# A change to a kernel

A Trainium2 kernel in raw Bass. Each change is traced through the code before it is run; then its result is given, and at the end why.

## The inputs

From the reference program:

~~~python
D_MODEL = 1024
BATCH = 1
SEQ = 1024
DEPTH = 1
HEAD_DIM_A = 128
KV_HEADS_A = 4
DILATED_GROUPS = ((128, 1), (512, 4), (2048, 16))
N_GROUPS_A = len(DILATED_GROUPS)
Q_HEADS_A = KV_HEADS_A * N_GROUPS_A
ROPE_THETA = 10000.0
GLA_HEADS = 4
GLA_DK = D_MODEL // 2 // GLA_HEADS
GLA_DV = D_MODEL // GLA_HEADS
GLA_LOWRANK = 16
GLA_GATE_TEMP = 16.0
GLA_CHUNK = 64
D_FF = -(-8 * D_MODEL // (3 * 256)) * 256
EPS = 1e-6
W_QA = Q_HEADS_A * HEAD_DIM_A
W_KA = KV_HEADS_A * HEAD_DIM_A
W_VA = KV_HEADS_A * HEAD_DIM_A
W_QB = GLA_HEADS * GLA_DK
W_KB = GLA_HEADS * GLA_DK
W_VB = GLA_HEADS * GLA_DV
W_RB = GLA_HEADS * GLA_DV
IN_SPLITS = (W_QA, W_KA, W_VA, W_QB, W_KB, W_VB, W_RB, GLA_LOWRANK, D_MODEL, D_MODEL)
D_IN = sum(IN_SPLITS)
D_OUT_A = W_VA
D_OUT_B = W_VB
kernel_name = "hybrid_dilated_attn_gla_swiglu"
_drawn_inputs = setup_inputs
def setup_inputs(seed: int = 0) -> dict:
    key = jax.random.key(seed)
    ks = jax.random.split(key, 20)
    f32 = jnp.float32
    def nrm(k, shape, scale):
        return jax.random.normal(k, shape, f32) * scale
    L = DEPTH
    return {
        "x": jax.random.normal(ks[0], (BATCH, SEQ, D_MODEL), f32),
        "positions": jax.random.randint(ks[1], (BATCH, 1), 0, 4096, dtype=jnp.int32)
                     + jnp.arange(SEQ, dtype=jnp.int32)[None, :],
        "norm1": 1.0 + nrm(ks[2], (L, D_MODEL), 0.05),
        "w_in": nrm(ks[3], (L, D_MODEL, D_IN), D_MODEL ** -0.5),
        "qn_a": 1.0 + nrm(ks[4], (L, HEAD_DIM_A), 0.05),
        "kn_a": 1.0 + nrm(ks[5], (L, HEAD_DIM_A), 0.05),
        "w_a_up": nrm(ks[6], (L, GLA_LOWRANK, W_KB), GLA_LOWRANK ** -0.5),
        "b_a": nrm(ks[7], (L, W_KB), 0.1),
        "gn_b": 1.0 + nrm(ks[8], (L, GLA_DV), 0.05),
        "w_proj_a": nrm(ks[9], (L, D_OUT_A, D_MODEL), D_OUT_A ** -0.5),
        "w_proj_b": nrm(ks[10], (L, D_OUT_B, D_MODEL), D_OUT_B ** -0.5),
        "w_out": nrm(ks[11], (L, D_MODEL, D_MODEL), 0.5 * D_MODEL ** -0.5),
        "norm2": 1.0 + nrm(ks[12], (L, D_MODEL), 0.05),
        "w_ffn_gate": nrm(ks[13], (L, D_MODEL, D_FF), D_MODEL ** -0.5),
        "w_ffn_up": nrm(ks[14], (L, D_MODEL, D_FF), D_MODEL ** -0.5),
        "w_ffn_down": nrm(ks[15], (L, D_FF, D_MODEL), 0.5 * D_FF ** -0.5),
    }
def setup_inputs(seed=0):
    import zlib
    import numpy as np
    out = dict(_drawn_inputs(seed))
    spreads = {}
    factors = {'norm1': 3.051,
     'qn_a': 8.0,
     'kn_a': 8.0,
     'w_a_up': 3.306,
     'b_a': 7.563,
     'gn_b': 7.083,
     'norm2': 2.828}
    for name, (base, spread) in spreads.items():
        noise = np.random.default_rng([zlib.crc32(name.encode()), seed]).standard_normal(out[name].shape)
        drawn = base * np.exp(spread * noise) if base else spread * noise
        out[name] = __import__('jax').numpy.asarray(drawn.astype(out[name].dtype))
    for name, factor in factors.items():
        out[name] = (out[name] * factor).astype(out[name].dtype)
    return out
~~~

## The kernel

This version passes the check below. Parts that the changes do not touch are left out, as marked.

~~~python
from contextlib import ExitStack
import concourse.bass as bass
from concourse import mybir
F32 = mybir.dt.float32
F32R = mybir.dt.float32r
I32 = mybir.dt.int32
ALU = mybir.AluOpType
ACT = mybir.ActivationFunctionType
AX = mybir.AxisListType
P = 128
HALF = 512
NEG = -1.0e30
# ... lines 13 to 18 left out
def decoder_layer(nc, x_d, pos_d, norm1_d, w_in_d, qn_d, kn_d, w_up_d, b_a_d, gn_d, w_pa_d, w_pb_d,
                  w_out_d, norm2_d, w_fg_d, w_fu_d, w_fd_d, inv_freq_d, out_d):
    S, D = x_d.shape[1], x_d.shape[2]
    NT = S // P
    NK = D // P
    FF = w_fg_d.shape[2]
    LR = w_up_d.shape[1]
    H = 4
    NG = 3
    DV = gn_d.shape[1]
# ... lines 29 to 38 left out
    EPS = 1e-6
    TEMP = 16.0
    assert S == 1024 and D == 1024 and DV == 256 and C_G + 2 * D == w_in_d.shape[2]
    TV, TA, TB, TC = 4, 8, 6, 6
    A0, B0, C0 = TV, TV + H * TA, TV + H * (TA + TB)
    RB0, RC0 = B0 // 4, B0 // 4 + H * TB // 3
    E0 = 2 * TV + 8 * H
    NC_IT = D // (2 * P)
# ... lines 47 to 82 left out
    act_hi = sb("act_hi", [P, NK, S], F32R)
    act_lo = sb("act_lo", [P, NK, S], F32R)
# ... lines 85 to 90 left out
    elast = small[:, 56:64]
    ost = small[:, 64:88].rearrange("p (a c) -> p a c", a=3)
    b_a_h = small[:, 88:89]
    mhalf = small[:, 48:56]
    with ExitStack() as mem:
# ... lines 96 to 101 left out
        state = sb("state", [P, 2, DV])
# ... lines 103 to 105 left out
        vtok = sb("vtok", [P, NT, DV])
        att = sb("att", [P, NT, P])
        khat = sb("khat", [P, NT, P])
        qh = sb("qh", [P, S])
# ... lines 110 to 122 left out
    with ExitStack() as mem:
        sb = on(mem)
        sb("to_oa", [P, to_tail + 4 * S])
        oa_hi = sb("oa_hi", [P, H, S], F32R)
        oa_lo = sb("oa_lo", [P, H, S], F32R)
# ... lines 128 to 199 left out
    with ExitStack() as mem:
# ... lines 201 to 208 left out
        ps = sb("ps", [P, 2, 2, HALF])
# ... lines 210 to 224 left out
    bank = [ctx.enter_context(nc.psum_tensor(f"bank{i}", [P, HALF], F32)) for i in range(5)]
    lvl_ps = ctx.enter_context(nc.psum_tensor("lvl_ps", [P, 2, HALF], F32))
    bank7 = ctx.enter_context(nc.psum_tensor("bank7", [P, HALF], F32))
    banks = [*(b[:, :] for b in bank), lvl_ps[:, 0, :], lvl_ps[:, 1, :], bank7[:, :]]
# ... lines 229 to 231 left out
    ok_ps = banks[7]
# ... lines 233 to 235 left out
    hi_done, lo_done = sem("hi_done"), sem("lo_done")
# ... lines 237 to 248 left out
    st_ready, st_evac = sem("st_ready"), sem("st_evac")
# ... lines 250 to 263 left out
    l_ready, l_mask, att_done = sem("l_ready"), sem("l_mask"), sem("att_done")
    kh_ready, kh_evac = sem("kh_ready"), sem("kh_evac")
    kv_ready, state_done = sem("kv_ready"), sem("state_done")
    o_sq, o_var, o_rstd, obn_done = sem("o_sq"), sem("o_var"), sem("o_rstd"), sem("obn_done")
    obt_ready, obt_evac, ob_gated, ob_out = sem("obt_ready"), sem("obt_evac"), sem("ob_gated"), sem("ob_out")
    stage_in = [sem(f"stage_in{i}") for i in range(4)]
    stage_hi, stage_lo = sem("stage_hi"), sem("stage_lo")
# ... lines 271 to 274 left out
    mix_ready, mix_step, y_done, yhi_done, ylo_done = (sem(n) for n in
                                                       ("mix_ready", "mix_step", "y_done", "yhi_done", "ylo_done"))
# ... lines 277 to 283 left out
    y_out = [sem(f"y_out{i}") for i in range(3)]
    sq_out = sem("sq_out")
    rd_in = [sem(f"rd_in{i}") for i in range(8)]
    dprod, d_evac, out_pool = sem("dprod"), sem("d_evac"), sem("out_pool")
    dx_in = [sem(f"dx_in{i}") for i in range(4)]
    MT = [(it, k) for it in range(NC_IT) for k in range(TC if it < 2 else 4)]
# ... lines 290 to 297 stand in the diff
    A_NEED = {0: 8, 1: 8, 2: 14, 3: 16, 4: 18, 5: 20, 6: 22}
    F0 = 2 * NK
    Y0 = G0 = 4 * NC_IT
    W0 = 7 * NPAIR
    SP0, SD0 = 0, 10
# ... lines 303 to 307 left out
    def alone(eng):
        eng.sem_inc(passed, 1)
    def store_stats(eng, h):
        eng.wait_ge(stat_sbd, h + 1)
        alone(eng)
        eng.dma_start(stat_d[bass.ds(h, 1)].rearrange("a u q -> (a u) q"), stat_sb[:, :]).then_inc(stat_out, 16)
    def load_stats(eng, h):
        sd = stat_d[bass.ds(h, 1)].rearrange("a u q -> (a u) q")
        eng.wait_ge(stat_out, 16 * h + 16)
        alone(eng)
        eng.wait_ge(c_wgt, 3 * h)
        alone(eng)
# ... lines 320 to 329 left out
    def store_weights(eng, h):
        eng.wait_ge(c_wgt, 3 * h + 3)
        alone(eng)
        eng.dma_start(wgt_d[bass.ds(h, 1)].rearrange("a g c t -> c (a g) t"), e8[:, :, :]).then_inc(wgt_out, 16)
    def load_weights(eng, h):
        eng.wait_ge(wgt_out, 16 * h + 16)
        alone(eng)
        eng.wait_ge(oa_out, 16 * h)
        alone(eng)
# ... lines 339 to 362 left out
    def rest_ps(c):
        return banks[4] if c % 2 else banks[7]
# ... lines 365 to 409 left out
    SETS = (XS, XS, YS, XS, YS, XS, XS)
# ... lines 411 to 450 left out
        for xh in range(2):
# ... lines 452 to 608 left out
    def _(pool):
# ... lines 610 to 692 left out
        def pool_head(h, tail):
# ... lines 694 to 716 left out
            last = ["o0", "o1", "o2", "o3"]
# ... lines 718 to 801 left out
        def ffn_pool(i, last=False):
# ... lines 803 to 837 left out
    def _(act):
        def hi_tile(k, turn, width=1024):
            act.wait_ge(raw_in[slot_of(k)], 16 * turn)
            act.copy(w_hi[:, slot_of(k), 0:width], w_raw[:, slot_of(k), 0:width]).then_inc(hi_done, 1)
# ... lines 842 to 910 left out
        def act_head_a(h, behind):
# ... lines 912 to 915 left out
            for s in range(16):
# ... lines 917 to 943 left out
                for j in UNITS_AT.get(s, []):
                    if 2 <= j < NB + 2:
# ... lines 946 to 951 left out
                        else:
                            lo = P if (b == 0 or b >= 4) else 0
# ... lines 954 to 956 left out
                for j in EXP_AT.get(s, []):
                    if j < NB:
                        act.wait_ge(neg_max, NB * h + j + 1)
                        for i in range(2):
                            g, _, prev = unit(j, i)
                            lo = 0 if prev else P
# ... lines 963 to 976 left out
        act.wait_ge(gate_out[0], 16 * (2 * NK + 4))
        act.wait_ge(gate_out[1], 16 * (2 * NK + 4))
        leave_phase(act)
        enter_phase(act, 2)
        def act_head(h, tail):
# ... lines 982 to 996 left out
            def act_e(p):
# ... lines 998 to 1001 left out
                t = qh[:, 2 * P * p:2 * P * p + 2 * P]
                if tail:
                    act.wait_ge(kv_ready, 8 * (h - 1) + 2 * p + 2)
                act.activation(t, bcum[:, 2 * P * p:2 * P * p + 2 * P], ACT.Exp,
                               scale=1.0 / TEMP).then_inc(e_done, 1)
                if tail:
                    act.wait_ge(state_done, 8 * (h - 1) + 2 * p + 2)
                act.activation(elast[:, 2 * p:2 * p + 2], bcum[:, 2 * P * p + P - 1:2 * P * p + 2 * P:P],
                               ACT.Exp, scale=1.0 / TEMP).then_inc(el_done, 1)
            for s in range(2 * TB):
                k, xh = s // 2, s % 2
                if xh == 0:
                    act.wait_ge(st_ready, base + 2 * k)
                    for n in HI_B.get(k, []):
                        hi_tile(n, RB0 + 2 * h + n // 3 + 1)
                act.wait_ge(st_ready, base + s + 1)
                if k == 0:
                    act.wait_ge(l_ready, 8 * h)
                    act.copy(kf[:, HALF * xh:HALF * xh + HALF], banks[xh]).then_inc(st_evac, 1)
                elif k == 1:
                    act.mul(qf[:, HALF * xh:HALF * xh + HALF], banks[xh], SCALE).then_inc(st_evac, 1)
                else:
                    if not tail and s == 8:
                        act.wait_ge(oa_out, 16 * H)
                    if s < 8:
                        if s == 4:
                            act.wait_ge(kv_ready, 8 * h)
                            if not tail:
                                act.wait_ge(wgt_out, 16 * H)
                        act.copy(vtok[:, 2 * (s - 4):2 * (s - 4) + 2, :],
                                 banks[xh].rearrange("p (c d) -> p c d", d=DV)).then_inc(st_evac, 1)
# ... lines 1033 to 1038 stand in the diff
                    elif kind == "l":
                        act.wait_ge(kh_ready, 8 * h + j + 1)
                        act.wait_ge(kv_ready, 8 * h)
                        act.copy(khat[:, j, :], s_ps[:, P * (j % 4):P * (j % 4) + P]).then_inc(kh_evac, 1)
                    else:
# ... lines 1044 to 1058 stand in the diff
            act.wait_ge(o_sq, n)
            act.activation(osq[:, :], ps[:, 0:DV], ACT.Square,
                           accum_out=ost[:, 0, j:j + 1]).then_inc(o_sq, 1)
        def act_normed(h, j, ps):
            act.wait_ge(o_rstd, 8 * h + j + 1)
            act.wait_ge(obt_ready, 8 * h + (j - 1 if j >= 2 else 0))
            act.activation(obn[:, j % 2, :], ps[:, 0:DV], ACT.Copy,
                           scale=ost[:, 2, j:j + 1]).then_inc(obn_done, 1)
        def act_m(h, j):
            act_square(h, j, ok_ps)
            act_normed(h, j, ok_ps)
        def act_t(h, j):
            act.wait_ge(obt_ready, 8 * h + j + 1)
# ... lines 1072 to 1084 stand in the diff
                act.wait_ge(stage_in[i % 4], 16 * (i // 4 + 1))
                src = stage[:, i % 4, :]
            else:
                act.wait_ge(ob_gated, 4 * (H - 1) + 2 * (i - N_ST) + 2)
                src = ob_t[:, i - N_ST, :]
            dst = oa_hi[:, i, :] if i < H else act_hi[:, i - H, :]
            act.copy(dst, src).then_inc(stage_hi, 1)
        def sigmoid(i, w):
# ... lines 1093 to 1119 stand in the diff
            f, xh = w // 2, w % 2
            act.wait_ge(y_done, 4 * it + w + 1)
            if it >= 2:
                act.wait_ge(down_ready, 16 * (it - 1))
            act.copy(y_hi[xh][:, 2 * (it % 2) + f, :], gl[:, xh, 0, :]).then_inc(yhi_done, 1)
        for n, (it, k) in enumerate(MT):
            if n:
                used(n - 1)
                if n + 2 < N_MT:
                    hi_tile((n + 2) % 3, RC0 + (n + 2) // 3 + 1)
            if n == N_MT - 1:
                for kt in range(4):
                    m = N_MT + kt
                    act.wait_ge(raw_in[m % 3], 16 * (RC0 + m // 3 + 1))
                    act.copy(wout[:, kt, 0, :], w_raw[:, m % 3, :]).then_inc(hi_done, 1)
            if k < 4:
                sigmoid(it, k)
            if k in (1, 3):
                hi_y(it, k - 1)
                hi_y(it, k)
# ... lines 1140 to 1142 left out
        def turned(tt):
            cols = slice(P * (tt % 4), P * (tt % 4) + P)
            for kh, b in enumerate(turn_banks(tt)):
                f = ((f11, f12), (f21, f22))[tt // 4][kh]
                act.wait_ge(nt_ready, F0 + 2 * tt + kh + 1)
                act.copy(f[:, :, cols], banks[b].rearrange("p (kt n) -> p kt n", n=P)).then_inc(nt_hi, 1)
# ... lines 1149 to 1183 left out
        act.wait_ge(lo_done, C0 + N_MT + 4)
# ... lines 1185 to 1247 left out
        def pair_act(p, e, i, last=False):
# ... lines 1249 to 1315 left out
    def _(dve):
        def lo_tile(n, k, width=1024):
            dve.wait_ge(hi_done, n + 1)
            dve.tensor_tensor(w_lo[:, slot_of(k), 0:width], w_raw[:, slot_of(k), 0:width],
                              w_hi[:, slot_of(k), 0:width].bitcast(F32), ALU.subtract).then_inc(lo_done, 1)
# ... lines 1321 to 1431 left out
        def dve_head_a(h, behind):
# ... lines 1433 to 1467 left out
            def dve_unit(j):
                if j < NB:
# ... lines 1470 to 1473 left out
                    for i in range(2):
                        g, n, prev = unit(j, i)
                        lo = 0 if prev else P
# ... lines 1477 to 1511 left out
        def dve_head(h, tail):
            def dve_z(xh):
# ... lines 1514 to 1517 left out
                dve.tensor_scalar(zm[:, :], o_ps, b_a_h[:, 0:1], 0.0, ALU.add, ALU.min).then_inc(z_min, 1)
# ... lines 1519 to 1523 left out
                for c in range(4):
                    cols = slice(HALF * xh + P * c, HALF * xh + P * c + P)
                    dve.tensor_tensor_scan(bcum[:, cols], zm[:, P * c:P * c + P], za[:, P * c:P * c + P], 0.0,
                                           ALU.add, ALU.subtract).then_inc(b_done, 1)
            def dve_f(p):
                cols = slice(2 * P * p, 2 * P * p + 2 * P)
                if p == 0:
                    dve.wait_ge(st_evac, E0 + 2 * TB * h + 3)
                if p == 2:
                    dve.wait_ge(st_evac, E0 + 2 * TB * h + 4)
                dve.wait_ge(kh_ready, 8 * h + (2 * (p - 1) if p >= 2 else 0))
                for lv in range(7):
                    m = 64 >> lv
                    dve.wait_ge(e_done, 36 * h + 9 * p + lv + 1)
                    fv, ev, kv, qv = (t.rearrange("p (n two m) -> p n two m", two=2, m=m) for t in
                                      (fbuf[:, p % 2, lv, :], dbuf[:, lv, :], kf[:, cols], qf[:, cols]))
                    dve.tensor_tensor(fv[:, :, 0, :], kv[:, :, 0, :], ev[:, :, 0, :], ALU.mult)
                    dve.tensor_tensor(fv[:, :, 1, :], qv[:, :, 1, :], ev[:, :, 1, :], ALU.mult).then_inc(f_done, 1)
                dve.wait_ge(e_done, 36 * h + 9 * p + 8)
                dve.tensor_tensor(fbuf[:, p % 2, 7, :], kf[:, cols], dbuf[:, 7, :], ALU.mult).then_inc(f_done, 1)
                dve.wait_ge(e_done, 36 * h + 9 * p + 9)
                t = qh[:, cols]
                dve.tensor_tensor(t, qf[:, cols], t, ALU.mult).then_inc(f_done, 1)
            def dve_l(c):
                n = 8 * h + c
                dve.wait_ge(l_ready, n + 1)
                dve.wait_ge(att_done, n)
                for b in range(2):
                    dve.tensor_tensor(lvm[:, 4 * b:4 * b + 4, :],
                                      lvl_ps[:, b, :].rearrange("p (l t) -> p l t", t=P),
                                      gmask[:, 4 * b:4 * b + 4, :], ALU.mult).then_inc(l_mask, 1)
                dve.wait_ge(l_mask, 2 * n + 2)
                if c == 0:
                    dve.wait_ge(kv_ready, 8 * h)
                dve.tensor_reduce(att[:, c, :], lvm[:, :, :].rearrange("p l t -> p t l"), AX.X,
                                  ALU.add).then_inc(att_done, 1)
            for s in range(2 * TB):
                k, xh = s // 2, s % 2
                if xh == 0:
                    for n in HI_B.get(k, []):
                        lo_tile(B0 + TB * h + n, n)
                for kind, j, jh in jobs_b(s, h, tail):
                    if kind == "z":
                        dve_z(j)
                    elif kind == "l":
                        if not tail and j == 0:
                            dve.wait_ge(pool_const, 8 + 24)
                        dve_l(j)
                    elif kind == "m":
                        dve_m(jh, j, ok_ps)
                if s in F_AFTER:
                    dve_f(F_AFTER[s])
                if tail and s == 4:
                    dve_gate(h - 1)
                if not tail and s == 0:
                    merge_diffs(H - 1)
                if not tail and s == 1:
                    merge_norm(H - 1)
                if not tail and s == 3:
                    merge_mul(H - 1, 0)
                if not tail and s == 4:
# ... lines 1585 to 1601 stand in the diff
            dve.wait_ge(g_done, h + 1)
            for j in range(4):
                e, xh = j // 2, j % 2
                dve.wait_ge(obt_evac, 8 * h + 4 * xh + 4)
                t = ob_t[:, e, HALF * xh:HALF * xh + HALF]
                dve.scalar_tensor_tensor(out=t, in0=t, scalar=gn[:, e:e + 1],
                                         in1=g_t[:, e, HALF * xh:HALF * xh + HALF], op0=ALU.mult,
                                         op1=ALU.mult).then_inc(ob_gated, 1)
        dve_head(0, False)
        with dve.Fori(1, H) as h:
            dve_head(h, True)
        def split_lo(i):
            dve.wait_ge(stage_hi, i + 1)
            src = stage[:, i % 4, :] if i < N_ST else ob_t[:, i - N_ST, :]
# ... lines 1616 to 1641 stand in the diff
            kt = 2 * (it % 2) + f
            dve.tensor_tensor(y_lo[xh][:, kt, :], a, y_hi[xh][:, kt, :].bitcast(F32), ALU.subtract).then_inc(ylo_done, 1)
        def down_add(base, d):
            tt, nh = d // 2, d % 2
            dve.wait_ge(down_ready, base + d + 1)
            t = xk[:, tt, HALF * nh:HALF * nh + HALF]
# ... lines 1648 to 1651 left out
            dve.tensor_tensor(t, banks[4 + d % 4], t, ALU.add).then_inc(acc_done, 1)
        for n, (it, k) in enumerate(MT):
            if n and k != 4 and n + 2 < N_MT:
                lo_tile(C0 + n + 2, (n + 2) % 3)
            if n == N_MT - 1:
                for kt in range(4):
                    m = N_MT + kt
                    dve.wait_ge(hi_done, C0 + m + 1)
                    dve.tensor_tensor(wout[:, kt, 1, :], w_raw[:, m % 3, :], wout[:, kt, 0, :].bitcast(F32),
                                      ALU.subtract).then_inc(lo_done, 1)
            if k in (1, 3):
                merge(it, k - 1)
                merge(it, k)
            if k == 4:
                for d in range(16):
                    if d == 4:
                        lo_tile(C0 + n + 2, (n + 2) % 3)
                    down_add(16 * it, d)
        def normed2(tt):
# ... lines 1671 to 1675 left out
            dve.scalar_tensor_tensor(out=xn[:, :], in0=xk[:, tt, :], scalar=rstd[:, tt:tt + 1], in1=grow[:, :],
                                     op0=ALU.mult, op1=ALU.mult).then_inc(xn_done, 1)
# ... lines 1678 to 1683 left out
        def s1_sum(tt):
# ... lines 1685 to 1687 left out
            dve.tensor_tensor(s1f[:, :, :], f21[:, :, cols], f22[:, :, cols], ALU.add).then_inc(sum_dve, 1)
# ... lines 1689 to 1705 left out
        def w_lo_gu(p, e, j, last=False):
            dve.wait_ge(whi_done, W0 if last else wn(p, j))
# ... lines 1708 to 1712 left out
            lo, hi = (t[:, w_slot(p, j), :].rearrange("p (kt n) -> p kt n", n=P) for t in (wq_lo, wq_hi))
            dve.tensor_tensor(lo, src, hi.bitcast(F32), ALU.subtract).then_inc(wlo_done, 1)
# ... lines 1715 to 1824 left out
        def pair_dve(p, e, i, last=False):
# ... lines 1826 to 1873 left out
            dve.tensor_tensor(out(2), ab(e == 0, 5), q0, ALU.add).then_inc(evac, 1)
# ... lines 1875 to 1909 left out
        with dve.Fori(1, NF_IT - 1) as i:
# ... lines 1911 to 1914 left out
        pair_dve(2 * ND + 1, 1, ND, last=True)
        dve.wait_ge(prod, done(NPAIR - 1, 6))
        dve.wait_ge(sum_pool, SP0 + 4 * ND)
        dve.tensor_tensor(yq(3), ab(False, 6), p1b[:, 1, :], ALU.add).then_inc(evac, 1)
        def d_out(q, m):
            dve.wait_ge(dprod, 4 * q + m + 1)
            x, y = banks[XS[m]], banks[YS[m]]
            if q == 1:
                dve.wait_ge(dx_in[0], 16)
                dve.tensor_tensor(pd[:, 1, m, :], x, xq[:, 0, m, :], ALU.add).then_inc(d_evac, 1)
            elif q == 2:
                dve.wait_ge(p1_done, NPAIR + m + 1)
                dve.tensor_tensor(pd[:, 2, m, :], y, pd[:, 0, m, :], ALU.add).then_inc(d_evac, 1)
            elif q == 3:
                dve.wait_ge(out_pool, 16)
                dve.tensor_tensor(pd[:, 1, m, :], x, pd[:, 0, m, :], ALU.add).then_inc(d_evac, 1)
            elif q == 4:
                dve.wait_ge(ym_done, YM0 + 4 + m + 1)
                dve.tensor_tensor(pd[:, 1, m, :], y, pd[:, 1, m, :], ALU.add).then_inc(d_evac, 1)
            elif q == 5:
                dve.wait_ge(ym_done, YM0 + m + 1)
                dve.tensor_tensor(pd[:, 2, m, :], x, pd[:, 2, m, :], ALU.add).then_inc(d_evac, 1)
            else:
                dve.wait_ge(ym_done, YM0 + 8 + m + 1)
                dve.tensor_tensor(pd[:, 0, m, :], x, pd[:, 0, m, :], ALU.add).then_inc(d_evac, 1)
# ... lines 1940 to 1946 left out
        for m in range(4):
            d_out(6, m)
    @block.tensor
    def _(pe):
        def three(ps, lhs_hi, lhs_lo, rhs_hi, rhs_lo, first, last, onto=False):
# ... lines 1952 to 1961 stand in the diff
                mm = three(ps, w_hi[:, slot, cols], w_lo[:, slot, cols],
                           hi[:, kt, t], lo[:, kt, t], kt == 0, kt == kts - 1)
            return mm
        def four(ps, j):
            tiles, c0, n = QK[j]
            for i, tt in enumerate(tiles):
                o = ps[:, P * n * i:P * n * i + P * n].rearrange("p (c d) -> p c d", d=P)
                toks = slice(P * tt, P * tt + P)
                for kt in range(NK):
                    cols = slice(P * kt, P * kt + P)
                    mm = three(o, act_hi[:, kt, toks], act_lo[:, kt, toks],
                               w_hi[:, c0:c0 + n, cols], w_lo[:, c0:c0 + n, cols], kt == 0, kt == NK - 1)
            return mm
        def turn_x(g):
            xh, kt = g // NK, g % NK
# ... lines 1977 to 1979 left out
            for i in range(4):
                mm = pe.transpose(turn_bank(g)[:, P * i:P * i + P],
                                  xin[:, 4 * xh + i, P * kt:P * kt + P], ident[:, :])
            mm.then_inc(nt_ready, 1)
# ... lines 1984 to 1986 left out
        for j in range(8):
            if j < 2:
                pe.wait_ge(lo_done, 2 * j + 2)
                pe.wait_ge(nt_lo, 8)
            if j >= 3:
                pe.wait_ge(st_evac, j - 2)
            four(banks[j % 3], j).then_inc(st_ready, 1)
# ... lines 1994 to 1996 left out
            if j == 3:
                pe.wait_ge(ab_lo_done, 1)
                pe.wait_ge(nt_lo, 16)
                for xh in range(2):
                    t = slice(HALF * xh, HALF * xh + HALF)
                    for kt in range(NK):
                        pe.matmul(banks[3 + xh][0:2 * LR, :], ab_w[:, kt, :], act_hi[:, kt, t], start=(kt == 0),
                                  stop=False)
                        mm = pe.matmul(banks[3 + xh][0:2 * LR, :], ab_w[:, kt, :], act_lo[:, kt, t], start=False,
                                       stop=(kt == NK - 1))
                    mm.then_inc(ab_ready, 1)
# ... lines 2008 to 2010 left out
        def pe_head_a(h, behind):
            def pe_s(b):
# ... lines 2013 to 2020 left out
                for i in range(2):
# ... lines 2022 to 2031 left out
                    mm = pe.matmul(o if prev else o[:, P:], q, kk, start=True, stop=True)
                mm.then_inc(s_ready, 1)
            def pe_t(b):
                pe.wait_ge(p_done, NU * h + 2 * b + 2)
                if b == 0:
                    pe.wait_ge(stat_sbd, h)
                pe.wait_ge(pt_evac, NB * h + b)
                for i in range(2):
                    _, _, prev = unit(b, i)
                    for kb in range(0 if prev else 1, 2):
                        at = P * (2 * i + kb)
                        mm = pe.transpose(pt_ps[:, at:at + P], sm[:, b % 3, i, P * kb:P * kb + P], ident[:, :])
                mm.then_inc(pt_ready, 1)
            def pe_pv(b):
# ... lines 2046 to 2049 left out
                for i in range(2):
# ... lines 2051 to 2055 left out
                    mm = pe.matmul(o, vt[:, u, :], pt[:, b % 2, i, 1, :], start=not prev, stop=True)
                mm.then_inc(pv_ready, 1)
            for s in range(16):
# ... lines 2059 to 2068 left out
                else:
                    pe.wait_ge(st_evac, 2 * TV + 8 * h + (6 if s == 15 else s - 10))
                if s < 8:
                    four(bank_a(s), s).then_inc(st_ready, 1)
                else:
                    stream(bank_a(s), s // 2 - 4, act_hi, act_lo, s % 2, slot=s // 2 - 4).then_inc(st_ready, 1)
                if 2 <= s < 10:
# ... lines 2076 to 2078 left out
                    for i in range(4):
                        mm = pe.transpose(banks[6][:, P * i:P * i + P], rot[:, j % 2, i, :], ident[:, :])
                    mm.then_inc(t2_ready, 1)
# ... lines 2082 to 2096 left out
        def v_stream(ps, j):
            for i in range(2):
                toks = slice(P * (2 * j + i), P * (2 * j + i) + P)
                o = ps[:, DV * i:DV * i + DV].rearrange("p (e d) -> p e d", d=P)
                for kt in range(NK):
                    cols = slice(P * kt, P * kt + P)
                    mm = three(o, act_hi[:, kt, toks], act_lo[:, kt, toks],
                               w_hi[:, 0:3:2, cols], w_lo[:, 0:3:2, cols], kt == 0, kt == NK - 1)
            return mm
        def pe_head(h, tail):
            base = E0 + 2 * TB * h
            if not tail:
# ... lines 2109 to 2119 left out
            def pe_l(c):
# ... lines 2121 to 2123 left out
                if c % 4 == 0:
                    pe.wait_ge(st_evac, base + 3 + c // 4)
# ... lines 2126 to 2133 left out
                pe.transpose(s_ps[:, P * (c % 4):P * (c % 4) + P], fbuf[:, p % 2, 7, cols], ident[:, :]
                             ).then_inc(kh_ready, 1)
            for s in range(2 * TB):
                k, xh = s // 2, s % 2
                if xh == 0 and k != 3:
                    pe.wait_ge(lo_done, B0 + TB * h + (4 if k == 2 else k + 1))
                pe.wait_ge(st_evac, base + (s - 1 if tail or s else 0))
                if 4 <= s < 8:
                    v_stream(banks[xh], s - 4).then_inc(st_ready, 1)
                else:
                    stream(banks[xh], k, act_hi, act_lo, xh).then_inc(st_ready, 1)
                if s in after_a:
                    pe.wait_ge(*after_a[s])
                if not tail and s == 4:
                    pe.wait_ge(t2_evac, 8 * H)
                for kind, j, jh in jobs_b(s, h, tail):
                    if kind == "z":
                        pe_z(j)
                    elif kind == "l":
                        pe_l(j)
                    else:
                        (pe_m if kind == "m" else pe_t)(jh, j)
        def pe_m(h, c, ps=ok_ps, other=0):
            n = 8 * h + c
            p, cols = c // 2, slice(P * (c % 2), P * (c % 2) + P)
            pe.wait_ge(att_done, n + 1)
            pe.wait_ge(kh_evac, n + 1)
            pe.wait_ge(st_evac, E0 + 2 * TB * h + 5 + c // 2)
            pe.wait_ge(obn_done, n - other)
            pe.wait_ge(state_done, n)
            pe.matmul(ps[:, 0:DV], att[:, c, :], vtok[:, c, :], start=True, stop=(c == 0))
            if c:
                pe.matmul(ps[:, 0:DV], qh[:, P * c:P * c + P], state[:, c % 2, :], start=False, stop=True)
            pe.matmul(ps[:, DV:2 * DV], khat[:, c, :], vtok[:, c, :], start=True, stop=True
                      ).then_inc(kv_ready, 1)
        def pe_t(h, c):
            pe.wait_ge(obn_done, 8 * h + c + 1)
            pe.wait_ge(obt_evac, 8 * h + c)
            for e in range(2):
                mm = pe.transpose(bank3[:, P * e:P * e + P], obn[:, c % 2, P * e:P * e + P], ident[:, :])
            mm.then_inc(obt_ready, 1)
        pe_head(0, False)
        with pe.Fori(1, H) as h:
            pe_head(h, True)
# ... lines 2178 to 2206 stand in the diff
                tt, nh = d // 2, d % 2
# ... lines 2208 to 2213 stand in the diff
                    ky, sl = 2 * (it % 2) + kt, (n_of[(it, 4)] + kt) % 3
                    mm = three(banks[4 + d % 4], y_hi[tt // 4][:, ky, cols], y_lo[tt // 4][:, ky, cols],
                               w_hi[:, sl, out], w_lo[:, sl, out], kt == 0, kt == 1)
                mm.then_inc(down_ready, 1)
        def turn(tt):
            pe.wait_ge(xn_done, NT + tt + 1)
            for kh, b in enumerate(turn_banks(tt)):
                for i in range(4):
                    mm = pe.transpose(banks[b][:, P * i:P * i + P],
                                      xn[:, HALF * kh + P * i:HALF * kh + P * i + P], ident[:, :])
# ... lines 2224 to 2231 stand in the diff
            tt, nh = d // 2, d % 2
            if d % 8 == 0:
                pe.wait_ge(ylo_done, 4 * (NC_IT - 1) + 3 + d // 8)
            pe.wait_ge(acc_done, J0 + (d - 3 if d >= 4 else 0))
            cols = slice(P * (tt % 4), P * (tt % 4) + P)
            out = slice(HALF * nh, HALF * nh + HALF)
            for kt in range(4):
                if d == 0:
                    pe.wait_ge(lo_done, C0 + N_MT + kt + 1)
                mm = three(banks[4 + d % 4], y_hi[tt // 4][:, kt, cols], y_lo[tt // 4][:, kt, cols],
                           wout[:, kt, 0, out], wout[:, kt, 1, out], kt == 0, kt == 3)
            mm.then_inc(down_ready, 1)
            if d >= 4 and d % 2 == 0:
                if d == 4:
                    pe.wait_ge(y_done, 4 * NC_IT)
# ... lines 2247 to 2249 left out
        def product(p, e, j, start=False):
# ... lines 2251 to 2254 left out
            for kt in range(4):
                w, sl = slice(P * kt, P * kt + P), w_slot(p, j)
                mm = three(ps_, wq_hi[:, sl, w], wq_lo[:, sl, w], cav(j, 0, kt), cav(j, 1, kt),
                           j in (0, 2, 3) and kt == 0, kt == 3, onto=j not in (0, 2, 3))
            return mm
        def pair_pe(p, e, i):
            pe.wait_ge(sig_done if e == 0 else y_done, G0 + i)
# ... lines 2262 to 2299 left out
        for n in range(NSTEP):
            q, kt = n // FK, n % FK
            pe.wait_ge(wlo_done, W0 + 2 * n + 2)
            for m in range(4):
                if kt == 0:
# ... lines 2305 to 2310 left out
                    elif q == 2 and m == 0:
                        pe.wait_ge(y_done, Y0 + NF_IT)
# ... lines 2313 to 2323 left out
                mm = three(banks[SETS[q][m]], wq_hi[:, n % 4, toks], wq_lo[:, n % 4, toks],
# ... lines 2325 to 2349 left out
~~~

## The check

Each version is built for the chip and then run in the instruction-level simulator with its race detector on. The run must end, and the outputs must be finite and agree with the reference within bounds. A version can fail by a data race, a semaphore race, a deadlock, NaN or inf, wrong values, a read of memory that it has not written, or a refusal by the build. The simulator fills memory that was never written with NaN and refuses most reads of bytes that still belong to an earlier tile. The race detector takes semaphore waits and drains, with what follows from them, as order. Queue order serves between TensorE's matmuls and transposes, except in the row-tile case below; on another engine it does not order a compute instruction's write after an earlier compute instruction's read, whatever the distance. It also counts as data races, when nothing orders them, two engines on one PSUM bank and 32-partition quadrant, reads included; two matmuls from different row tiles of one tiling mode into one bank and quadrant; and two Pool instructions in which different Q7 cores both read or both write the same 16 partitions, the cores being counted from each operand's start partition. A wait on an engine's compute instruction covers its earlier compute instructions. Most reads of SBUF or PSUM bytes last written under another tensor's name are refused, padding included.

## Change 1, to the kernel above

~~~diff
--- before.py
+++ after.py
@@ -290,8 +290,11 @@
     n_of = {t: n for n, t in enumerate(MT)}
     N_MT = len(MT)
     J0 = 16 * (NC_IT - 2)
-    def mix_base(it, f):
-        return 4 if (it, f) == (NC_IT - 1, 0) else 0
+    def mix_banks(it, f, xh):
+        if (it, f) == (0, 1):
+            return 5 + xh, (4, 7)[xh]
+        b = 4 if (it, f) == (NC_IT - 1, 0) else 0
+        return b + xh, b + 2 + xh
     def turn_banks(tt):
         return ((0, 1), (2, 3), (0, 1), (2, 3), (0, 1), (2, 3), (1, 2), (4, 5))[tt]
     FIRST = [(0, 0), (1, 0), (0, 1), (1, 1), (0, 2), (1, 2), (0, 3), (1, 3), (0, 4), (1, 4), (0, 5), (1, 5), (0, 6)]
@@ -1033,6 +1036,8 @@
                     else:
                         act.wait_ge(ob_gated, 4 * h)
                         act.copy(g_t[:, (s - 8) // 2, HALF * xh:HALF * xh + HALF], banks[xh]).then_inc(st_evac, 1)
+                if s == 2 * TB - 1:
+                    act_silu(h)
                 for kind, j, jh in jobs_b(s, h, tail):
                     if kind == "z":
                         act_z(j)
@@ -1044,15 +1049,19 @@
                         (act_m if kind == "m" else act_t)(jh, j)
                 if s in E_AFTER:
                     act_e(E_AFTER[s])
-                if tail and s == 2:
-                    act_silu(h - 1)
+                if s == 7:
+                    act.preload_act_table_set("silu_and_others")
+                if h == H - 1 and s == 10:
+                    for i in range(3):
+                        split_hi(i)
                 if not tail and s == 1:
                     act_weights(H - 1)
         E_AFTER = {2: 0, 3: 1, 5: 2, 6: 3}
         def act_silu(h):
             act.wait_ge(st_evac, E0 + 2 * TB * (h + 1))
             act.activation(g_t[:, :, :], g_t[:, :, :], ACT.Silu).then_inc(g_done, 1)
-            act.preload_act_table_set("natural_log_exp_and_others")
+            if h < H - 1:
+                act.preload_act_table_set("natural_log_exp_and_others")
         def act_square(h, j, ps):
             n = 8 * h + j
             act.wait_ge(kv_ready, n + 1)
@@ -1072,13 +1081,11 @@
             act.wait_ge(ob_out, 16 * h)
             act.copy(ob_t[:, :, P * j:P * j + P],
                      bank3[:, 0:2 * P].rearrange("p (e t) -> p e t", e=2)).then_inc(obt_evac, 1)
-        act_head(0, False)
-        with act.Fori(1, H) as h:
-            act_head(h, True)
         def split_hi(i):
-            if i == 0:
+            if i == 1:
+                act.wait_ge(kh_ready, 8 * H - 2)
+            if i == 3:
                 act.wait_ge(kh_ready, 8 * H)
-                act.wait_ge(att_done, 8 * H)
             if i == H:
                 act.wait_ge(st_ready, 2 * B0 + 2 * TB * H)
             if i < N_ST:
@@ -1093,27 +1100,27 @@
             xh = w % 2
             act.wait_ge(gl_in[xh], 16 * (2 * i + w // 2 + 1))
             act.activation(gl[:, xh, :, :], gl[:, xh, :, :], ACT.Sigmoid).then_inc(sig_done, 1)
+        for h in range(H):
+            act_head(h, h > 0)
+        split_hi(3)
+        hi_tile(2, RC0 + 1)
         for c in range(4, 8):
             act_square(H - 1, c, rest_ps(c))
-            if c < 7:
-                split_hi(2 * (c - 4))
+            if c == 7:
+                split_hi(4)
             act_normed(H - 1, c, rest_ps(c))
             act_t(H - 1, c - 1)
-            if c < 7:
-                split_hi(2 * (c - 4) + 1)
-        split_hi(6)
-        split_hi(7)
-        act_silu(H - 1)
+        split_hi(5)
         act_t(H - 1, 7)
-        for i in range(8, H + 2 * H):
+        for i in range(6, H + 2 * H):
             split_hi(i)
-        hi_tile(2, RC0 + 1)
+        act.preload_act_table_set("sigmoid_and_others")
         leave_phase(act)
         enter_phase(act, 3)
         def used(n):
             i, k = MT[n]
             if k < 4:
-                act.wait_ge(mix_ready, 8 * i + 2 * k + 2)
+                act.wait_ge(mix_ready, (2, 6, 4, 8)[k] if i == 0 else 8 * i + 2 * k + 2)
             else:
                 act.wait_ge(down_ready, 16 * i + 16)
         def hi_y(it, w):
@@ -1585,17 +1592,19 @@
                     merge_mul(H - 1, 1)
                     merge_mul(H - 1, 2)
         F_AFTER = {2: 0, 3: 1, 5: 2, 7: 3}
-        def dve_m(h, c, ps):
+        def dve_m(h, c, ps, last=False):
             n = 8 * h + c
-            dve.wait_ge(o_sq, n + 1)
+            dve.wait_ge(kv_ready, n + 1)
+            alone(dve)
             if c == 0:
                 dve.tensor_copy(state[:, 1, :], ps[:, DV:2 * DV]).then_inc(state_done, 1)
-            else:
+            elif not last:
                 dve.wait_ge(state_done, n)
                 dve.wait_ge(el_done, 4 * h + c // 2 + 1)
                 dve.scalar_tensor_tensor(out=state[:, (c + 1) % 2, :], in0=state[:, c % 2, :],
                                          scalar=elast[:, c:c + 1], in1=ps[:, DV:2 * DV],
                                          op0=ALU.mult, op1=ALU.add).then_inc(state_done, 1)
+            dve.wait_ge(o_sq, n + 1)
             dve.tensor_scalar(ost[:, 1, c:c + 1], ost[:, 0, c:c + 1], 1.0 / DV, EPS,
                               ALU.mult, ALU.add).then_inc(o_var, 1)
         def dve_gate(h):
@@ -1616,26 +1625,27 @@
             hi, lo = (oa_hi[:, i, :], oa_lo[:, i, :]) if i < H else (act_hi[:, i - H, :], act_lo[:, i - H, :])
             dve.tensor_tensor(lo, src, hi.bitcast(F32), ALU.subtract).then_inc(stage_lo, 1)
         for c in range(4, 8):
-            dve_m(H - 1, c, rest_ps(c))
-            if c > 4:
-                split_lo(2 * (c - 5))
-                split_lo(2 * (c - 5) + 1)
-        split_lo(6)
-        split_lo(7)
+            dve_m(H - 1, c, rest_ps(c), last=c == 7)
+            if c == 4:
+                dve.wait_ge(kh_ready, 8 * H)
+                dve.wait_ge(att_done, 8 * H)
+            split_lo(c - 4)
+        lo_tile(C0 + 2, 2)
+        for i in range(4, 7):
+            split_lo(i)
         dve_gate(H - 1)
-        for i in range(8, H + 2 * H):
+        for i in range(7, H + 2 * H):
             split_lo(i)
-        lo_tile(C0 + 2, 2)
         leave_phase(dve)
         enter_phase(dve, 3)
         def merge(it, w):
             f, xh = w // 2, w % 2
-            b = mix_base(it, f)
+            pa_b, pb_b = mix_banks(it, f, xh)
             a, g = gl[:, xh, 0, :], gl[:, xh, 1, :]
-            dve.wait_ge(mix_ready, 8 * it + 4 * f + xh + 3)
+            dve.wait_ge(mix_ready, 5 + 2 * f + xh if it == 0 else 8 * it + 4 * f + xh + 3)
             dve.wait_ge(sig_done, 4 * it + w + 1)
-            dve.tensor_tensor(a, banks[b + xh], a, ALU.mult).then_inc(mix_step, 1)
-            dve.tensor_tensor(g, banks[b + 2 + xh], g, ALU.mult).then_inc(mix_step, 1)
+            dve.tensor_tensor(a, banks[pa_b], a, ALU.mult).then_inc(mix_step, 1)
+            dve.tensor_tensor(g, banks[pb_b], g, ALU.mult).then_inc(mix_step, 1)
             dve.wait_ge(mix_step, 8 * it + 2 * w + 2)
             dve.tensor_tensor(a, a, g, ALU.add).then_inc(y_done, 1)
             dve.wait_ge(yhi_done, 4 * it + w + 1)
@@ -1952,10 +1962,10 @@
             pe.matmul(ps, lhs_hi, rhs_hi, start=first, stop=False, skip_group_check=onto)
             pe.matmul(ps, lhs_hi, rhs_lo, start=False, stop=False, skip_group_check=onto)
             return pe.matmul(ps, lhs_lo, rhs_hi, start=False, stop=last, skip_group_check=onto)
-        def stream(ps, k, hi, lo, xh, kts=NK, staged=0, slot=None):
+        def stream(ps, k, hi, lo, xh, kts=NK, staged=None, slot=None):
             slot = slot_of(k) if slot is None else slot
             for kt in range(kts):
-                if staged:
+                if staged is not None:
                     pe.wait_ge(stage_lo, staged + kt + 1)
                 cols = slice(P * kt, P * kt + P)
                 t = slice(HALF * xh, HALF * xh + HALF)
@@ -2178,29 +2188,35 @@
         for c in range(4, 8):
             pe_m(H - 1, c, rest_ps(c), 1 if c > 4 else 0)
             if c == 7:
+                pe_t(H - 1, 6)
                 pe.wait_ge(st_evac, E0 + 2 * TB * H)
-                pe.wait_ge(stage_lo, H)
                 pe.wait_ge(lo_done, C0 + 1)
-                stream(banks[0], 0, oa_hi, oa_lo, 0, H).then_inc(mix_ready, 1)
-            pe_t(H - 1, c - 1)
-        pe_t(H - 1, 7)
+                stream(banks[0], 0, oa_hi, oa_lo, 0, H, staged=0).then_inc(mix_ready, 1)
+            pe_t(H - 1, c - 1 if c < 7 else 7)
         leave_phase(pe)
         def mix(it, f):
-            b = mix_base(it, f)
             for k in (2 * f, 2 * f + 1):
                 n = n_of[(it, k)]
                 pe.wait_ge(lo_done, C0 + n + 1)
                 for xh in range(2):
-                    w = 2 * f + xh
-                    if it == 0 and k == 0 and xh == 0:
-                        continue
+                    pa_b, pb_b = mix_banks(it, f, xh)
                     if k % 2 == 0:
-                        if b == 0 and 4 * it + w >= 2:
-                            pe.wait_ge(y_done, 4 * it + w - 1)
-                        stream(banks[b + xh], n, oa_hi, oa_lo, xh, H).then_inc(mix_ready, 1)
+                        if pa_b < 4:
+                            pe.wait_ge(y_done, 4 * it + 2 * f + xh - 1)
+                        stream(banks[pa_b], n, oa_hi, oa_lo, xh, H).then_inc(mix_ready, 1)
                     else:
-                        stream(banks[b + 2 + xh], n, act_hi, act_lo, xh,
-                               staged=H if it == 0 and k == 1 and xh == 0 else 0).then_inc(mix_ready, 1)
+                        stream(banks[pb_b], n, act_hi, act_lo, xh).then_inc(mix_ready, 1)
+        def first_mix():
+            stream(banks[mix_banks(0, 0, 1)[0]], 0, oa_hi, oa_lo, 1, H).then_inc(mix_ready, 1)
+            for k in (2, 1, 3):
+                pe.wait_ge(lo_done, C0 + k + 1)
+                for xh in range(2):
+                    b = mix_banks(0, k // 2, xh)[k % 2]
+                    if k == 2:
+                        stream(banks[b], k, oa_hi, oa_lo, xh, H).then_inc(mix_ready, 1)
+                    else:
+                        stream(banks[b], k, act_hi, act_lo, xh,
+                               staged=H if k == 1 and xh == 0 else None).then_inc(mix_ready, 1)
         def down(it):
             pe.wait_ge(lo_done, C0 + n_of[(it, 5)] + 1)
             for d in range(16):
@@ -2208,6 +2224,8 @@
                 if d % 8 == 0:
                     pe.wait_ge(ylo_done, 4 * it + 3 + d // 8)
                 pe.wait_ge(acc_done, 16 * it + (d - 3 if d >= 4 else 0))
+                if it == 0 and d == 2:
+                    pe.wait_ge(y_done, 4)
                 cols = slice(P * (tt % 4), P * (tt % 4) + P)
                 out = slice(HALF * nh, HALF * nh + HALF)
                 for kt in range(2):
@@ -2224,8 +2242,11 @@
                 mm.then_inc(nt_ready, 1)
         pe.wait_ge(l_mask, 16 * H)
         for it in range(NC_IT):
-            mix(it, 0)
-            mix(it, 1)
+            if it:
+                mix(it, 0)
+                mix(it, 1)
+            else:
+                first_mix()
             if it < 2:
                 down(it)
         for d in range(16):
~~~

### Trace

1. Hunks in order.
 - `mix_base` becomes `mix_banks`: (0,1) gets banks 5/6 and 4/7.
 - ACT head: `act_silu(h)` moves to s=11, "silu_and_others" is preloaded at s=7, and `split_hi(0..2)` runs at s=10 of head 3.
 - `act_silu`: the log/exp preload is skipped on the last head.
 - `split_hi`: its waits become kh_ready 8H-2 at i=1 and 8H at i=3; the att_done wait goes.
 - ACT heads are unrolled in Python, the ACT tail is reordered, and `used` has a new mix_ready table.
 - `dve_m`: the `o_sq` wait moves below the state update, kv_ready is waited first, and `last` drops the final update.
 - DVE tail is reordered; `merge` gets new banks and counts.
 - PE: `stream` takes staged=None, the tail has `pe_t` 6 ahead of the first mix, `first_mix` is added, and `down` gets a y_done wait.

2. Mix counts at it=0. The tail stream gives mix_ready 1. `first_mix` gives 2 (k=0, xh=1), 3 and 4 (k=2), 5 and 6 (k=1), 7 and 8 (k=3). `used` waits (2, 6, 4, 8) for k=0..3, which matches. `merge` waits 5+2f+xh: 5, 6, 7, 8, each the second product of its pair; the first product is earlier on PE. For it=1 the old formula gives 8+3=11, after k=0 (9, 10) and k=1 xh=0 (11). Counts close.

3. Does the weight order deadlock? PE needs tile 2 (lo_done C0+3) before tile 1's products. ACT issues `hi_tile(2, RC0 + 1)` right after `split_hi(3)`, and DVE issues `lo_tile(C0 + 2, 2)` before `split_lo(4)`. Of the mix_ready counts, tile 3 needs only used(0)=2 on ACT. Slot 2 was last read by the streams of head 3; ACT has passed st_ready base+12 at s=11, so the overwrite is ordered. Closed.

4. Banks of the first mix. k=2 writes banks 5 and 6 (`lvl_ps`); `pe.wait_ge(l_mask, 16 * H)` covers DVE's reads. k=3 writes banks 4 and 7, last read by `act_normed` at c=7 and c=6; `pe_t(H - 1, 7)` waits obn_done 8H. `down(0)`: d=0 uses bank 4 and d=1 bank 5, both read by merge w=2, covered by ylo_done 3. d=2 uses bank 6 and d=3 bank 7, read by merge w=3, covered by `pe.wait_ge(y_done, 4)`. For it=1, f=0 the banks 0 to 3 wait y_done 3 and 4, past merges w=0 and 1. Closed.

5. Silu at s=11. The last g_t copy is ACT's own and `act.wait_ge(st_evac, E0 + 2 * TB * (h + 1))` covers all 12. `dve_gate(h - 1)` waits g_done h. The next overwrite of g_t waits `ob_gated, 4 * h`. The last exp of the head is `act_e(3)` after s=6, ahead of the preload at s=7. Square and Copy in the new set: the Trainium skill calls cheap functions filler of every set and gives square a 1-ULP budget, but does not list this set. Nothing wrong is shown.

6. Early splits. `split_hi(0)` at s=10 of head 3 writes `oa_hi[:, 0, :]` with only a stage_in wait. Which head tensor lies under those bytes, and what the stage loader waits for, are in left-out lines; so this place gives no verdict. `split_hi(4)` still waits st_ready 72+48=120, all streams over act_hi. The later `split_lo` calls follow DVE's waits on kh_ready 8H and att_done 8H. With staged=0 PE waits stage_lo 1 to 4; DVE reaches `split_lo(3)` after `dve_m(7)`, whose kv_ready comes from `pe_m(7)`, already issued. No cycle there.

7. `dve_m`. Before: `dve.wait_ge(o_sq, n + 1)` stood ahead of the read of `ps[:, DV:2 * DV]`. Now it reads
 `dve.wait_ge(kv_ready, n + 1)`, `alone(dve)`, then at c=0 `dve.tensor_copy(state[:, 1, :], ps[:, DV:2 * DV])`.
 ACT's side: `act.wait_ge(kv_ready, n + 1)`, `act.wait_ge(o_sq, n)`, then `act.activation(osq[:, :], ps[:, 0:DV], ACT.Square, ...)`.
 Are the two reads in one bank? `ps` is `ok_ps = banks[7]`, one [P, 512] fp32 tensor, 2048 bytes per partition, exactly one bank. DV=256, so ACT reads bytes 0 to 1023 and DVE bytes 1024 to 2047, on all four quadrants. The Trainium skill's PSUM page says two different engines on one bank and quadrant collide at disjoint columns too, ScalarE read against VectorE read included, and the check counts reads.

8. Does anything else order them? Trip h=0, c=0, n=0: DVE waits kv_ready 1; ACT waits kv_ready 1 and o_sq 0, which is vacuous. Both are released by the same matmul. `alone(dve)` is `eng.sem_inc(passed, 1)`, an increment with no wait. Middle trip n=3: DVE waits kv_ready 4, state_done 3 (its own) and el_done 2 (an Exp well before the Square); ACT waits kv_ready 4 and o_sq 3. The earlier Square n=2 is behind both, but Square n=3 and DVE's update n=3 are still open to each other. ACT waits on no state_done between them; its earlier waits cannot cover an update that needs the very same kv_ready. DVE's new `o_sq` wait comes only after the read.

9. Tail, c=4..6: `rest_ps(c)` is bank 7 or 4, again one bank for both halves, and the same pair is open. Only c=7 escapes, since `last` skips the update. `act_normed` stays safe, as o_rstd follows o_var, which DVE issues after the o_sq wait; so the Square is the only ACT partner at fault.

10. Ranking. The unordered ACT and DVE reads of bank 7 appear first at head 0, chunk 0, and repeat in nearly every chunk, on any schedule since one matmul frees both. The unseen overlay of `oa_hi` and the stage loader come only at head 3. The forecast is a data race by PSUM bank conflict between the Square and the state update.

Verdict before the run: it fails with a data race (chance of passing: 4 in 100).

### Result

The version failed with a data race.

~~~text
PsumBankConflict: PSUM bank conflict (core 0): DVE READ(bank7) and the earlier Activation READ(bank7) both use PSUM bank 7, partitions 0-31, and nothing orders them: the earlier instruction is Activation instruction #534 and engine DVE is only synchronized with Activation instructions through #532.
Prior Instruction I-2799 : ACT Activation wait:S[o_sq]>=0 out=[dt.float32@osq_set:[[256, 128], [1, 256]], dt.float32@small_set+64:[[128, 128], [1, 1]]] in=[dt.float32@bank7_set:[[512, 128], [1, 256]], 0, 1, 0] func=ActivationFunctionType.Square  update:S[o_sq]++1
Current Instruction I-5587 : DVE TensorCopy out=[dt.float32@state_set+256:[[512, 128], [1, 256]]] in=[dt.float32@bank7_set+256:[[512, 128], [1, 256]]]  update:S[state_done]++1
~~~

## Trying a fix

Steps 7 to 9 found this: Activation #534 is the Square, I-5587 the `state` copy in `dve_m`, both on bank 7. One repair is an order between the two. Making `act_square` wait for `state_done` keeps the early update and covers the tail; chunk 31 has no update.

~~~diff
--- before.py
+++ after.py
@@ -1067,4 +1067,6 @@
             act.wait_ge(kv_ready, n + 1)
             act.wait_ge(o_sq, n)
+            if n < 8 * H - 1:
+                act.wait_ge(state_done, n + 1)
             act.activation(osq[:, :], ps[:, 0:DV], ACT.Square,
                            accum_out=ost[:, 0, j:j + 1]).then_inc(o_sq, 1)
~~~

Every update now finishes its PSUM read before its Square starts, and the guard avoids count 32, which never comes. No cycle appears: outside chunk 31 `act_normed` follows directly and already needs DVE's `o_var` from the same `dve_m`, and the Exp into `elast` is ahead on ACT. The remaining risk is a fault hidden until now, chiefly the early `oa_hi` splits over left-out tensors and stage loads, or the moved activation table preload. Chance of passing: 77 in 100.

The patched version passed the check.

The pass confirms that the order from `state_done` to the Square closes the conflict and that the forecast's open risks, the early splits and the moved preload, do not trip the check; the patched version was not run on a chip. The patch cures the fault and keeps the early update. It gives up any overlap of the Square with that update. The printed tail calls the same `act_square`, so no other place needs mending.

## Why change 1 failed

The deciding rule is in the check and on the Trainium skill's PSUM page, which agree that reads count: an ACT read and a DVE read of one bank and quadrant need an order, disjoint columns included. Before the change, `dve.wait_ge(o_sq, n + 1)` stood first in `dve_m` and supplied it. That page reports the pair as measured on trn2, with mostly wrong data when the reads overlap, so the fault is real wherever they meet in time.

The trace in hindsight. The forecast was right. Steps 7 and 8 decided it, and the message confirms head 0, chunk 0. Step 9 also holds for the tail: c=4 to 6 had the same pair open in bank 7 or 4, and the patched version orders it there through the same `act_square`; no run reported that place.

Step 6 rested on left-out lines for the bytes under `oa_hi` and the stage loader. The patched version keeps the early `split_hi(0)` at s=10, so the simulator accepts it. Step 5 left open whether the preloaded Silu set holds Square and Copy; that preload also stays in the patched version, though a simulator pass does not settle the chip's tables.

To carry over. When a wait on another engine's PSUM access is moved later or swapped for a wait on the producing matmul, check whether both engines' accesses fall in one bank and quadrant, disjoint columns and read against read included. If they do, waits must order the two accesses, directly or through a third engine, or the accesses must lie in different banks or quadrants.
